# A change to a kernel

A Trainium2 kernel in Tile. Each change is traced through the code before it is run; then its result is given, and at the end why.

## The inputs

From the reference program:

~~~python
D_MODEL = 1024
BATCH = 1
SEQ = 256
DEPTH = 1
N_HEADS_A = 8
HEAD_DIM = 64
N_KV_GROUPS = 2
Q_PER_GROUP = N_HEADS_A // N_KV_GROUPS
D_ATTN = N_HEADS_A * HEAD_DIM
D_KV = N_KV_GROUPS * HEAD_DIM
CMP_BLOCK = 32
CMP_STRIDE = 16
CMP_HIDDEN = 256
SLC_BLOCK = 64
N_SELECT = 16
N_LOCAL = 2
WINDOW = 512
Q_CHUNK = 128
ATTN_SCALE = HEAD_DIM ** -0.5
NEG = -1e30
FORCE_SCORE = 1e4
D_RNN = D_MODEL
N_RNN_BLOCKS = 16
RNN_BLOCK = D_RNN // N_RNN_BLOCKS
CONV_WIDTH = 4
LRU_C = 8.0
D_FF = 4 * D_MODEL
EPS = 1e-6
IN_SIZES = (D_ATTN, D_KV, D_KV, D_KV, D_KV, D_KV, D_KV, N_HEADS_A * 3, D_RNN, D_RNN, D_MODEL, D_MODEL)
IN_SPLITS = tuple(int(v) for v in np.cumsum(IN_SIZES)[:-1])
D_IN = int(sum(IN_SIZES))
NA_HEADS = 8
NB_HEADS = 8
NB_KV_HEADS = 2
GRID_W = 64
NA_KH_MAX = 8
NA_KW = 16
WIN = 128
BLOCK = 128
ROPE_THETA = 10000.0
D_FF_2 = 2816
WIDTH_A = NA_HEADS * HEAD_DIM
WIDTH_BQ = NB_HEADS * HEAD_DIM
WIDTH_BKV = NB_KV_HEADS * HEAD_DIM
_drawn_inputs = setup_inputs
def setup_inputs(seed=0):
    out = dict(first_inputs(seed))
    for name, value in second_inputs(seed + 1).items():
        if name != "x":
            out[name + "_2"] = value
    return out
def setup_inputs(seed=0):
    import zlib
    import numpy as np
    out = dict(_drawn_inputs(seed))
    spreads = {}
    factors = {'norm1_w': 6.506,
     'cmp_pos_k': 8.0,
     'cmp_pos_v': 3.28,
     'conv_b': 3.733,
     'lru_b_a': 8.0,
     'lru_b_i': 8.0,
     'norm2_w': 2.992,
     'ffn1_norm_2': 6.591,
     'mix_norm_2': 8.0,
     'na_rpb_2': 6.469,
     'sink_logit_2': 8.0,
     'ffn2_norm_2': 7.382,
     'final_norm_2': 2.737}
    for name, (base, spread) in spreads.items():
        noise = np.random.default_rng([zlib.crc32(name.encode()), seed]).standard_normal(out[name].shape)
        drawn = base * np.exp(spread * noise) if base else spread * noise
        out[name] = __import__('jax').numpy.asarray(drawn.astype(out[name].dtype))
    for name, factor in factors.items():
        out[name] = (out[name] * factor).astype(out[name].dtype)
    return out
~~~

## The kernel

This version passes the check below. Parts that the changes do not touch are left out, as marked.

~~~python
import numpy as np
import concourse.bacc as bacc
import concourse.bass as bass
import concourse.tile as tile
from concourse import mybir
from concourse.bass_utils import run_bass_kernel_spmd
F32 = mybir.dt.float32
F32R = mybir.dt.float32r
AF = mybir.ActivationFunctionType
ALU = mybir.AluOpType
AX = mybir.AxisListType
P = 128
T = 256
D = 1024
KD = D // P
DFF1 = 4096
DFF2 = 2816
# ... lines 18 to 25 stand in the diff
        self.pieces = []
        self.loc = {}
        self.fresh = True
    def add(self, key, name, rows, cols):
        w = sum(n for _, n in cols)
        room = PIECE if len(self.pieces) > EARLY else PIECE // 2
        if self.fresh or not self.pieces or self.pieces[-1][0] + w > room:
            self.pieces.append([0, []])
            self.fresh = False
        p = self.pieces[-1]
        self.loc[key] = (len(self.pieces) - 1, p[0], w)
        p[1].append((name, rows, cols))
        p[0] += w
    def close(self):
        self.fresh = True
    def chunks(self):
        out, i, n = [], 0, len(self.pieces)
        while i < n:
            c = 1 if i < SINGLE else 2
# ... lines 45 to 58 left out
def _constants():
    p = np.arange(P)
    out = {}
    out["ident"] = np.eye(P)
# ... lines 63 to 111 left out
        parts.append(np.asarray(a[n][0]).reshape(16, P).T)
    w2k = np.asarray(a["cmp_k_w2"][0])
    w2v = np.asarray(a["cmp_v_w2"][0])
    for h in range(2):
        parts += [w2k[h * P:(h + 1) * P], w2k[h * P:(h + 1) * P]]
    for h in range(2):
        parts.append(w2v[h * P:(h + 1) * P])
    return first, np.ascontiguousarray(np.concatenate(parts, 1))
NVEC = 14 * 8
NVEC2 = 32 + 256 + 128
CONST = _constants()
CONST_1 = ("causal", "cmp_add", "cmp_ok", "kcmask", "vcmask", "sum2")
# ... lines 124 to 134 stand in the diff
    def buf(self, k):
        while len(self.bufs) <= k // 4:
            self.bufs.append(self.big(f"{self.name}_{len(self.bufs)}", F32R, (P, 2, 4, T)))
        return self.bufs[k // 4]
    def both(self, k):
        return self.buf(k)[:, :, k % 4, :]
    def tile(self, k):
        return [self.buf(k)[:, a, k % 4, :] for a in range(2)]
    def pair(self, p):
        q = 2 * p % 4
        return [self.buf(2 * p)[:, a, q:q + 2, :] for a in range(2)]
class Prog:
    def __init__(self, nc, tc, ctx_pools, d, dbg=None):
# ... lines 148 to 151 left out
        self.groups = []
        self.n_wide = 0
    def step(self, fn, blocks=()):
        for key, name, rows, cols in blocks:
            self.plan.add(key, name, rows, cols)
        self.steps.append((fn, [b[0] for b in blocks]))
    def prepare(self):
# ... lines 159 to 162 left out
        for ci, ch in enumerate(self.chunks):
# ... lines 164 to 167 left out
            for i in ch:
                self.chunk_of[i] = (ci, x)
# ... lines 170 to 173 left out
        self.n_dma = 0
        self.n_split = 0
        self.hi_ins = []
        self.lo_ins = []
        self.x_ins = []
        self.raw_ins = []
    def load_to(self, c):
        while self.n_dma <= min(c, len(self.chunks) - 1):
            ci = self.n_dma
            o, w = self.off[ci]
            if ci >= SINGLE or ci % (4 if ci < EARLY else 2) == 0:
                pool = "big" if ci < SINGLE else "raw"
# ... lines 186 to 194 stand in the diff
    def split_to(self, i):
        nc = self.nc
        while self.n_split <= min(i, len(self.plan.pieces) - 1):
            p = self.n_split
            ci, x = self.chunk_of[p]
            self.load_to(max(ci + 2, SINGLE))
            w = self.plan.pieces[p][0]
            src = self.raw[ci][:, x:x + w]
            hi = self.pools["whi"].tile([P, PIECE], F32R, tag="whi", name=f"whi{p}")
# ... lines 204 to 214 stand in the diff
            self.n_split += 1
    def wt(self, key):
        p, o, w = self.plan.loc[key]
        self.split_to(p + 2)
        hi, lo = self.split[p]
        return hi[:, o:o + w], lo[:, o:o + w]
    def behind(self, ins, before):
        self.tc.add_manual_dep(ins.ins, before.ins.name, mybir.DependencyInfo(mybir.DependencyClass.NoSync, mybir.DependencyReason.DATA),
                               reason="order")
        return ins
    def table(self, group, **kw):
        ins = self.nc.scalar.activation(**kw)
        if not self.groups or self.groups[-1][0] != group:
            self.groups.append((group, []))
        if len(self.groups) > 1:
            for before in self.groups[-2][1]:
# ... lines 231 to 236 stand in the diff
        return self.pools["big"].tile(list(shape), dt, tag="big", name=name)
    def tmp(self, name, dt=F32, n=512, tag="tmp"):
        return self.pools["tmp"].tile([P, n], dt, tag=tag, name=name)
    def small(self, shape, name, dt=F32):
        return self.pools["sm"].tile(list(shape), dt, tag="sm" + str(int(np.prod(shape[1:]))), name=name)
    def mm3(self, out, wh, wl, xh, xl, start, stop):
        mm = self.nc.tensor.matmul
        for r, (a, b) in enumerate(((xh, wh), (xh, wl), (xl, wh))):
            mm(out, a, b, start=start and r == 0, stop=stop and r == 2, skip_group_check=True)
# ... lines 246 to 252 stand in the diff
        mm(bank[:, :T], wl, x[:, 0, :], start=False, stop=stop, skip_group_check=True)
    def banks(self, name):
        out = []
        for nn in range(2):
            tag = WIDE[self.n_wide % len(WIDE)]
            self.n_wide += 1
            out.append(self.ps(tag, f"{name}_{nn}"))
        return out
    def fold(self, out, bs):
        for nn, b in enumerate(bs):
            o = out[:, nn * T:(nn + 1) * T]
            self.nc.scalar.activation(out=o, in_=b[:, T:], func=AF.Copy)
            self.nc.vector.tensor_tensor(out=o, in0=b[:, :T], in1=o, op=ALU.add)
    def split2(self, hi, lo, src, scale=1.0):
        nc = self.nc
        if isinstance(scale, float) and scale == 1.0:
            nc.scalar.activation(out=hi, in_=src, func=AF.Copy)
            nc.vector.tensor_tensor(out=lo, in0=src, in1=hi.bitcast(F32), op=ALU.subtract)
        else:
            nc.scalar.activation(out=hi, in_=src, func=AF.Copy, scale=scale)
            nc.vector.scalar_tensor_tensor(out=lo, in0=src, scalar=scale, in1=hi.bitcast(F32), op0=ALU.mult, op1=ALU.subtract)
    def fm(self, tag, name, nk, npair, x, evac, rows=None, cols=None, lead=2, hold=2, after=None):
# ... lines 275 to 277 left out
        def part(p, k0, k1):
            blocks = [((tag, k, n), name, rows(k), cols(n)) for k in range(k0, k1) for n in (2 * p, 2 * p + 1)]
            def fn():
                if k0 == 0:
                    st[p] = self.banks(f"{tag}_{p}")
                for k in range(k0, k1):
                    for nn in range(2):
                        wh, wl = self.wt((tag, k, 2 * p + nn))
                        self.mm_wide(st[p][nn], wh, wl, x(k), k == 0, k == nk - 1)
# ... lines 287 to 306 left out
def build(nc, tc, d, out, es, dbg=None):
    pools = {}
    def pool(name, bufs, space=None):
        kw = {"space": space} if space is not None else {}
        pools[name] = es.enter_context(tc.tile_pool(name=name, bufs=bufs, **kw))
# ... lines 312 to 326 left out
    G = Prog(nc, tc, pools, d, dbg)
    one = pools["one"]
    V = {}
    S = {}
    def keep(name, shape, dt=F32):
        t = one.tile(list(shape), dt, tag=name, name=name)
        S[name] = t
# ... lines 334 to 337 left out
    def constants(key, names):
        n = sum(CONST[k].shape[1] for k in names)
        t = one.tile([P, n], F32, tag="cst", name=key)
        o = 0
        for k in names:
            w = CONST[k].shape[1]
            S[k] = t[:, o:o + w]
            o += w
        return nc.sync.dma_start(out=t, in_=d[key])
    def both(name, shape, n=None):
        t = G.big(name, F32R, (P, 2) + tuple(shape))
        return t[:, 0], t[:, 1]
    def setup():
        hot = G.tmp("hot")
        nc.vector.memset(hot, 1.0)
        hb = G.ps("t", "hot")
        for n in (512, 384):
            nc.tensor.matmul(hb[:, :n], hot[:, :P], hot[:, :n], start=True, stop=True)
        warm = G.small((P, 1), "warm")
        nc.vector.memset(warm, 1.0)
        nc.scalar.activation(out=warm, in_=warm, func=AF.Sigmoid)
# ... lines 359 to 364 stand in the diff
        nc.sync.dma_start(out=vec, in_=d["vec"])
        for k in range(8):
            nc.sync.dma_start(out=res[:, k:k + 1, :], in_=d["x"][:, k:k + 1, :])
            G.load_to(k)
        vec2 = keep("vec2", (P, NVEC2))
        o = 0
        for k in _VEC:
            V[k] = vec[:, o:o + 8]
            o += 8
        V["pos"] = vec2[:, 0:32].rearrange("p (k j) -> p k j", k=2)
        V["w2k"] = vec2[:, 32:288].rearrange("p (h c) -> p h c", h=2)
        V["w2v"] = vec2[:, 288:416].rearrange("p (h c) -> p h c", h=2)
        S["u0"] = Parts(G.big, "u0")
        for k in range(8):
            h, l = S["u0"].tile(k)
            w = V["norm1"][:, k:k + 1]
            if k:
                hi = nc.scalar.activation(out=h, in_=res[:, k, :], func=AF.Copy, scale=w)
# ... lines 383 to 385 left out
            G.x_ins.append((hi, lo))
    def rstd_of(ss, name, n=2, add=EPS):
        v = G.small((P, n), "v_" + name)
        nc.vector.tensor_scalar(out=v, in0=ss, scalar1=1.0 / D, scalar2=add, op0=ALU.mult, op1=ALU.add)
        r = G.small((P, n), "rs_" + name)
        S["pow"] = nc.gpsimd.tensor_tensor(out=r, in0=v, in1=S["mhalf"][:, :n], op=ALU.pow)
        return r
    def sumsq_acc(key, p, src, scale=None):
        if p == 0:
            S[key] = pools["half"].tile([P, 512], F32, tag="half", name=key)
            dst = S[key]
        else:
            dst = G.tmp(f"{key}_{p}")
        if scale is None:
            nc.scalar.activation(out=dst, in_=src, func=AF.Square)
        else:
            for k in range(2):
                nc.scalar.activation(out=dst[:, k * T:(k + 1) * T], in_=src[:, k * T:(k + 1) * T], func=AF.Square,
                                     scale=scale[:, k:k + 1])
        if p:
            nc.vector.tensor_tensor(out=S[key], in0=S[key], in1=dst, op=ALU.add)
    def sumsq_cols(keys):
# ... lines 408 to 421 stand in the diff
    def two(rb):
        return rb[:, None, :].to_broadcast([P, 2, T])
    def pair(t, p):
        return t[:, 2 * p:2 * p + 2, :]
    def v2(b):
        return b.rearrange("p (k t) -> p k t", k=2)
    def norm_in(key, wkey, acc):
        def nxt(p):
            if p == 0:
                S[key] = Parts(G.big, key)
            for k in (2 * p, 2 * p + 1):
                G.split2(*S[key].tile(k), S["res"][:, k, :], V[wkey][:, k:k + 1])
            sumsq_acc(acc, p, pair(S["res"], p).rearrange("p k t -> p (k t)"))
        return nxt
    def norm_fin(acc, name, copy=False):
        with tc.high_priority():
            v = sumsq_cols([acc])[:, 0, :, 0]
            if copy:
                ss = G.small((P, 2), "ssc" + name)
                nc.vector.tensor_copy(ss, v)
                v = ss
            r = rstd_of(v, name)
            norm_row(r, name)
    def norm_row(r, name):
        S["col" + name] = r
        S["rb" + name] = bcast(r, name)
    G.step(setup)
    xu = lambda k: S["u0"].both(k)
    def norm0():
        G.behind(nc.sync.dma_start(out=keep("ident", (P, P)), in_=d["ident"]), G.raw_ins[9])
        for p in range(4):
            if p == 0:
# ... lines 454 to 463 stand in the diff
        nc.vector.tensor_tensor(out=v2(kv), in0=v2(b), in1=two(S["rbA"]), op=ALU.mult)
        S["cmpA"] = G.big("cmpA", shape=(P, 4, 512))
        src = S["cmpA"][:, 0:2, :].rearrange("p g (k t) -> p g k t", k=2)
        S["cmp_src"] = src
        kv3 = kv.rearrange("p (k t) -> p k t", k=2)
        for g in range(2):
            nc.gpsimd.dma_start(out=src[0:64, g], in_=kv3[64 * g:64 * g + 64])
            S["kv_ins"] = nc.gpsimd.dma_start(out=src[64:128, g, :, 0:T - 1], in_=kv3[64 * g:64 * g + 64, :, 1:T])
    HALF = (slice(0, 64), slice(64, 128))
    def put_q(q, t):
        for s in range(2):
            own, other = HALF[s], HALF[1 - s]
# ... lines 476 to 484 left out
    def ev_q(p, b):
        if p == 0:
            S["q"] = G.big("q_1", F32R, (P, 2, 4, T))
        t = G.tmp(f"q{p}")
        nc.vector.scalar_tensor_tensor(out=v2(t), in0=v2(b), scalar=-0.125, in1=two(S["rbA"]), op0=ALU.mult, op1=ALU.mult)
        put_q(lambda s: S["q"][:, s, 2 * p:2 * p + 2, :], v2(t))
    def ev_k(p, b):
        t = G.big("k_1", F32R, (P, 2048))
        S["kh"] = t[:, 0:1024].rearrange("p (s b t) -> p s b t", s=2, b=2)
        S["kl"] = t[:, 1024:2048].rearrange("p (s b t) -> p s b t", s=2, b=2)
        t = G.tmp("k_sb")
        nc.vector.tensor_tensor(out=v2(t), in0=v2(b), in1=two(S["rbA"]), op=ALU.mult)
# ... lines 497 to 504 stand in the diff
        S["vh"], S["vl"] = (t[:, 768 * a:768 * a + 768].rearrange("p (i b c) -> p i b c", i=2, b=2) for a in range(2))
        for v in (S["vh"], S["vl"]):
            nc.gpsimd.memset(v[:, :, :, 64:128].bitcast(F32), 0.0)
        gts = keep("gates", (P, 2, 24))
        hc = G.small((P, 2), "halfcol")
        nc.vector.tensor_scalar(out=hc, in0=S["colA"], scalar1=0.5, scalar2=None, op0=ALU.mult)
        banks = [G.ps("g", f"vg{i}") for i in range(2)]
        for k in range(8):
            wh, wl = G.wt(("vg", k))
            xh, xl = S["u0"].tile(k)
            for i in range(2):
                sl = slice(i * P, (i + 1) * P)
                G.mm3(banks[i][:, :280], wh, wl, xh[:, sl], xl[:, sl], k == 0, k == 7)
        for i in range(2):
            for br in range(2):
                h, l = (S[key][:, i, br].rearrange("p (u c) -> p u c", u=3)[:, 0:3:2, :] for key in ("vh", "vl"))
                src = banks[i][:, br * P:(br + 1) * P].rearrange("p (g c) -> p g c", g=2)
                G.split2(h, l, src, S["colA"][:, i:i + 1])
            nc.scalar.activation(out=gts[:, i, :], in_=banks[i][:, 256:280], func=AF.Tanh, scale=hc[:, i:i + 1])
        nc.vector.tensor_scalar(out=gts, in0=gts, scalar1=1.0, scalar2=0.5, op0=ALU.add, op1=ALU.mult)
# ... lines 525 to 534 left out
    def cmp_x():
        t = G.big("cmpB", F32R, (P, 2, 16, 64))
        S["cxs"] = t
        for kv in range(2):
# ... lines 539 to 544 left out
            pos = V["pos"][:, kv, None, :, None].to_broadcast([P, 2, 16, 1])
            G.split2(h[:, :, :, 15:16], l[:, :, :, 15:16], pos)
    def cmp_w1(q):
        kv, j0 = q // 4, 4 * (q % 4)
        def fn():
# ... lines 550 to 552 left out
            for j in range(j0, j0 + 4):
                w = G.wt(("cw1", kv, j))
                for r in range(2):
                    nc.tensor.matmul(b[:64, :], S["cxs"][:, kv, j, :], w[r], start=j == 0 and r == 0, stop=j == 15 and r == 1,
                                     skip_group_check=True)
# ... lines 558 to 561 left out
        G.step(fn, [(("cw1", kv, j), ("cmp_k_w1", "cmp_v_w1")[kv], [(j * P, P)], [(0, T)]) for j in range(j0, j0 + 4)])
    def cmp_hT():
# ... lines 564 to 574 left out
        for g in range(2):
            nc.vector.tensor_tensor(out=h3[:, :, g, 0:15], in0=h3[:, :, g, 0:15], in1=pos.to_broadcast([P, 4, 15]), op=ALU.add)
    def cmp_fin():
# ... lines 578 to 580 left out
        nc.vector.scalar_tensor_tensor(out=u, in0=u, scalar=1.0, in1=hid, op0=ALU.add, op1=ALU.mult)
        nc.scalar.activation(out=u, in_=u, func=AF.Tanh, scale=float(np.sqrt(2.0 / np.pi)))
        nc.vector.scalar_tensor_tensor(out=hid, in0=u, scalar=1.0, in1=hid, op0=ALU.add, op1=ALU.mult)
    def cmp_w2():
        hid = S["cmp_hid"]
        rep = G.tmp("cmp_rep")[:, :256].rearrange("p (h r c) -> p h r c", h=2, r=4)
        nc.vector.tensor_copy(rep, hid[:, 1, :, None, :].to_broadcast([P, 2, 4, 32]))
# ... lines 588 to 590 left out
        for ht in range(2):
            nc.tensor.matmul(b[:, 64:128], rep[:, ht].rearrange("p r c -> p (r c)"), V["w2v"][:, ht, :],
                             start=ht == 0, stop=ht == 1, skip_group_check=True)
        kc = b[:, 0:32].rearrange("p (s n) -> p s n", s=2)
        kl = G.small((P, 32), "kcl").rearrange("p (s n) -> p s n", s=2)
# ... lines 596 to 598 left out
        nc.vector.tensor_tensor(out=vc.rearrange("p (s c) -> p s c", s=8), in0=b[:, None, 64:128].to_broadcast([P, 8, 64]),
                                in1=S["vcmask"][:, :, None].to_broadcast([P, 8, 64]), op=ALU.mult)
# ... lines 601 to 607 left out
    def cmp_attn():
        b = G.ps("s", "cmps")
        for i in range(2):
            for j in range(4):
                for s in range(2):
                    o = i * 256 + j * 64 + s * 32
                    nc.tensor.matmul(b[:, o:o + 32], S["q"][:, s, j, i * P:(i + 1) * P], S["kc"][:, s, :], start=True, stop=True,
                                     skip_group_check=True)
        t = G.tmp("cmpt", n=256)
        b3 = b.rearrange("p (a u n) -> p a u n", u=2, n=16)
        nc.vector.tensor_tensor(out=t.rearrange("p (a n) -> p a n", n=16), in0=b3[:, :, 0, :],
                                in1=S["cmp_add"].rearrange("p (a n) -> p a n", n=16), op=ALU.add)
        nc.vector.tensor_tensor(out=t.rearrange("p (a n) -> p a n", n=16), in0=t.rearrange("p (a n) -> p a n", n=16),
                                in1=b3[:, :, 1, :], op=ALU.add)
        t3 = t.rearrange("p (a n) -> p a n", n=16)
        mx = G.small((P, 16), "cmpm")
        nc.vector.tensor_reduce(out=mx, in_=t3, axis=AX.X, op=ALU.min)
        nc.vector.tensor_tensor(out=t3, in0=t3, in1=mx[:, :, None].to_broadcast([P, 16, 16]), op=ALU.subtract)
        G.table("exp", out=t, in_=t, func=AF.Exp, scale=-1.0)
        nc.vector.tensor_tensor(out=t, in0=t, in1=S["cmp_ok"], op=ALU.mult)
        sm = G.small((P, 16), "cmpsum")
        nc.vector.tensor_reduce(out=sm, in_=t3, axis=AX.X, op=ALU.add)
        nc.vector.tensor_scalar(out=sm, in0=sm, scalar1=1e-20, scalar2=None, op0=ALU.max)
        rc = G.small((P, 16), "cmprc")
        nc.vector.reciprocal(rc, sm)
        f = G.small((P, 16), "cmpf")
# ... lines 634 to 637 left out
        nc.vector.tensor_tensor(out=t3, in0=t3, in1=f[:, :, None].to_broadcast([P, 16, 16]), op=ALU.mult)
        pt = G.ps("t", "cmppt")
        for i in range(2):
            nc.tensor.transpose(pt[:, i * P:(i + 1) * P], t[:, i * P:(i + 1) * P], S["ident"])
        G.split2(S["pch"], S["pcl"], pt[:, :T])
    def scores2(name, q, kh, kl):
        bs = [G.ps("s", f"S{name}{s}") for s in range(2)]
        for s in range(2):
            for i in range(2):
                o = slice(i * T, i * T + T)
                nc.tensor.matmul(bs[s][:, o], q(s, i), kh(s), start=True, stop=False, skip_group_check=True)
                nc.tensor.matmul(bs[s][:, o], q(s, i), kl(s), start=False, stop=True, skip_group_check=True)
        return bs
    def softmax(name, segs, post):
        n = len(segs)
        nm = G.small((P, n), "nm" + name)
        for c, (t, b, mask, on_act) in enumerate(segs):
            nc.vector.tensor_tensor_reduce(out=t, in0=b, in1=mask, scale=1.0, scalar=3e38, op0=ALU.add, op1=ALU.min,
                                           accum_out=nm[:, c:c + 1])
        fin = post(nm)
        sm = G.small((P, n), "sm" + name)
        for c, (t, b, mask, on_act) in enumerate(segs):
            G.table("exp", out=t, in_=t, func=AF.Exp, scale=-1.0, bias=nm[:, c:c + 1], accum_out=sm[:, c:c + 1])
        f = fin(sm)
        for c, (t, b, mask, on_act) in enumerate(segs):
            if on_act:
                nc.scalar.activation(out=t, in_=t, func=AF.Copy, scale=f[:, c:c + 1])
            else:
                nc.vector.tensor_scalar(out=t, in0=t, scalar1=f[:, c:c + 1], scalar2=None, op0=ALU.mult)
    def probs_T(name, tiles, dst):
        for s in range(2):
            pt = G.ps("t", f"pt{name}{s}")
            ts = tiles(s)
            for e, t in enumerate(ts):
                nc.tensor.transpose(pt[:, e * P:(e + 1) * P], t, S["ident"])
# ... lines 673 to 677 left out
    def nsa_scores(u, j):
# ... lines 679 to 686 left out
        for s in range(2):
            for o, i, keys in parts:
                nc.tensor.matmul(o(s), qs(s, i), keys(kh[:, s]), start=True, stop=False, skip_group_check=True)
                nc.tensor.matmul(o(s), qs(s, i), keys(kl[:, s]), start=False, stop=True, skip_group_check=True)
# ... lines 691 to 700 left out
        def fin(sm):
            f = G.small((P, 2 * n), "f" + nm_)
# ... lines 703 to 708 left out
    def nsa_T(br, j):
# ... lines 710 to 712 left out
        else:
            w = S[f"at1{j}"]
# ... lines 715 to 719 left out
    def nsa_pv(br, p):
# ... lines 721 to 724 left out
        for kb in range(2):
            for s in range(2):
                for a, x in TERMS:
                    pt = S["pt", br][s][x].rearrange("p (j t) -> p j t", j=2)
                    nc.tensor.matmul(o[:, :, P:] if kb else o, vs[a][:, kb, br, 64 * s:64 * s + 128], pt[:, :, T:] if kb else pt[:, :, :T],
                                     start=br + kb + s + a + x == 0, stop=br + kb + s == 3 and x == 1, skip_group_check=True)
    def nsa_cmp_pv(j):
        o = S["o1"][:, (j % 2) * T:(j % 2) * T + T]
        for a, x in ((S["vch"], S["pch"]), (S["vcl"], S["pch"]), (S["vch"], S["pcl"])):
            nc.tensor.matmul(o, a[:, j * P:(j + 1) * P], x, start=False, stop=False, skip_group_check=True)
    def nsa_out(p):
        G.split2(*(pair(S["q"][:, a], p) for a in range(2)), v2(S["o1"]))
    def rnn_prep():
        pr = keep("rp", (P, 4, 8))
        cc, ta, tb, tc_ = (pr[:, i, :] for i in range(4))
        G.behind(nc.gpsimd.tensor_scalar(out=ta, in0=V["lam"], scalar1=-1.0, scalar2=None, op0=ALU.mult), S["pow"])
        nc.vector.tensor_tensor(out=tb, in0=ta, in1=V["lam"], op=ALU.min)
        G.table("sigmoid", out=tc_, in_=tb, func=AF.Sigmoid, scale=-1.0)
        G.table("sigmoid", out=tb, in_=tb, func=AF.Sigmoid)
        nc.vector.reciprocal(tc_, tc_)
        nc.gpsimd.tensor_tensor(out=tb, in0=tb, in1=tc_, op=ALU.mult)
        w = G.small((P, 8), "sp_w")
        z = G.small((P, 8), "sp_z")
        z2 = G.small((P, 8), "sp_z2")
        nc.gpsimd.tensor_scalar(out=w, in0=tb, scalar1=2.0, scalar2=None, op0=ALU.add)
# ... lines 750 to 753 left out
        for k in (17, 15, 13, 11, 9, 7, 5, 3, 1):
            nc.gpsimd.tensor_scalar(out=w, in0=w, scalar1=1.0 / k, scalar2=None, op0=ALU.add)
# ... lines 756 to 758 left out
        nc.gpsimd.tensor_tensor(out=cc, in0=w, in1=ta, op=ALU.add)
        S["cc"] = cc
    def ev_xr(p, b):
# ... lines 762 to 764 left out
        t2 = G.tmp(f"xr{p}")
        nc.vector.tensor_tensor(out=v2(t2), in0=v2(b), in1=two(S["rbA"]), op=ALU.mult)
        x2 = v2(t2)
        for tt in range(2):
            t = 2 * p + tt
            nc.scalar.activation(out=xc[:, t, :], in_=x2[:, tt, :], func=AF.Identity, scale=V["conv3"][:, t:t + 1],
                                 bias=V["conv_b"][:, t:t + 1])
            for s in range(1, 4):
                nc.vector.scalar_tensor_tensor(out=xc[:, t, s:], in0=x2[:, tt, :T - s], scalar=V[f"conv{3 - s}"][:, t:t + 1],
                                               in1=xc[:, t, s:], op0=ALU.mult, op1=ALU.add)
# ... lines 775 to 777 left out
    def lru(p):
        def fn():
            if p == 0:
                S["ra"], S["rt"] = G.big("ra"), G.big("rt")
            for t in (2 * p, 2 * p + 1):
                b = G.ps("s", f"lru{t}")
                for m in range(2):
                    wh, wl = G.wt(("lru", t, m))
                    G.mmx(b[:, m * T:(m + 1) * T], wh, wl, S["xcp"].both(t), m == 0, True)
                G.table("sigmoid", out=S["ra"][:, t, :], in_=b[:, :T], func=AF.Sigmoid, bias=V["b_a"][:, t:t + 1])
                ig = G.tmp(f"ig{t}")
                G.table("sigmoid", out=ig[:, :T], in_=b[:, T:], func=AF.Sigmoid, bias=V["b_i"][:, t:t + 1])
                nc.scalar.activation(out=S["rt"][:, t, :], in_=S["ra"][:, t, :], func=AF.Tanh, scale=S["cc"][:, t:t + 1])
# ... lines 791 to 797 left out
    def rnn_exp():
        for p in range(4):
            for t in (2 * p, 2 * p + 1):
                G.table("exp", out=S["ra"][:, t, :], in_=S["ra"][:, t, :], func=AF.Exp, scale=S["cc"][:, t:t + 1])
            sq = G.tmp(f"asq{p}")
            nc.scalar.activation(out=v2(sq), in_=pair(S["ra"], p), func=AF.Square)
            nc.vector.scalar_tensor_tensor(out=pair(S["rt"], p), in0=v2(sq), scalar=1.0, in1=pair(S["rt"], p), op0=ALU.add,
                                           op1=ALU.mult)
    def rnn_sqrt():
        for h in range(2):
            sl = slice(4 * h, 4 * h + 4)
            G.table("sqrt", out=S["rt"][:, sl, :], in_=S["rt"][:, sl, :], func=AF.Sqrt, scale=-1.0)
# ... lines 810 to 812 left out
    def rnn_gelu():
        for h in range(2):
            sl = slice(4 * h, 4 * h + 4)
            G.table("gelu", out=S["rg"][:, sl, :], in_=S["rg"][:, sl, :], func=AF.Gelu_apprx_tanh)
    def rnn_scan(p):
        sl = slice(2 * p, 2 * p + 2)
        if p == 0:
            S["rnn"] = Parts(G.big, "rnn")
        for t in (2 * p, 2 * p + 1):
            nc.vector.tensor_tensor_scan(S["xc"][:, t, :], S["ra"][:, t, :], S["xc"][:, t, :], 0.0, ALU.mult, ALU.add)
        nc.vector.tensor_tensor(out=S["rg"][:, sl, :], in0=S["xc"][:, sl, :], in1=S["rg"][:, sl, :], op=ALU.mult)
        G.split2(*S["rnn"].pair(p), S["rg"][:, sl, :])
    def ev_tanh(key):
        def ev(p, b):
            if p == 0:
# ... lines 828 to 834 stand in the diff
        queue.append(("s", 0, j_))
        if j_:
            queue.append(("t", 1, j_ - 1))
        queue += [("s", 1, j_), ("t", 0, j_)]
    queue.append(("t", 1, 3))
    values = [(br, j) for j in (1, 3) for br in range(2)]
    def take():
        kind, br, j = queue.pop(0)
        G.step(lambda: (nsa_scores if kind == "s" else nsa_T)(br, j))
    def take_values():
        br, j = values.pop(0)
        if br:
            G.step(lambda: [nsa_cmp_pv(e) for e in (j - 1, j)])
        G.step(lambda: nsa_pv(br, j // 2))
        if br:
            G.step(lambda: nsa_out(j // 2))
    def fm1(tag, cols, p, ev, pool="g"):
        if isinstance(cols, int):
            c0 = cols
            cols = lambda n: [(c0 + n * P, P)]
        def fn():
            b = G.ps(pool, f"{tag}{p}")
# ... lines 857 to 863 stand in the diff
        rows = (("kcvc", lambda n: [((512, 640)[n], P)]), ("q", lambda n: [(n * 64, 64), (256 + n * 64, 64)]))
        def fn():
            S["kcvc"], S["q0"] = G.ps("g", "kcvc0"), G.ps("s", "q0")
            for k in range(8):
                ws = [(S[key][:, nn * T:(nn + 1) * T], *G.wt((tag, k, nn)), nn) for key, tag in (("kcvc", "kcvc"), ("q0", "q"))
                      for nn in range(2)]
                x = xu(k)
                for o, wh, wl, nn in ws:
                    for a in range(2):
                        nc.tensor.matmul(o, wh, x[:, a, :], start=k + nn + a == 0, stop=False, skip_group_check=True)
                for o, wh, wl, nn in ws:
                    nc.tensor.matmul(o, wl, x[:, 0, :], start=False, stop=k == 7, skip_group_check=True)
        G.step(fn, [((tag, k, n), W1, [(k * P, P)], cols(n)) for k in range(8) for tag, cols in rows for n in range(2)])
# ... lines 877 to 881 left out
    def merge(tag, wa, wb, ka, kb, xa, xb, rows_a, rows_b):
        done = []
        def mm(p, sfx, nk, x, key):
            b = G.ps("g", f"{tag}{sfx}{p}")
            for k in range(nk):
                for nn in range(2):
                    wh, wl = G.wt((tag + sfx, k, 2 * p + nn))
                    G.mmx(b[:, nn * T:(nn + 1) * T], wh, wl, x(k), k == 0 and nn == 0, k == nk - 1)
            t = pair(S[key], p)
            nc.vector.scalar_tensor_tensor(out=t, in0=t, scalar=1.0, in1=v2(b), op0=ALU.add, op1=ALU.mult)
        def fin(p):
# ... lines 893 to 895 left out
            nc.vector.tensor_tensor(out=t, in0=t, in1=pair(S["tgb"], p), op=ALU.add)
            G.split2(*S[tag].pair(p), t)
        def branch(p, sfx):
            w, nk, x, rows = ((wa, ka, xa, rows_a), (wb, kb, xb, rows_b))[sfx == "b"]
            G.step(lambda: mm(p, sfx, nk, x, "tg" + sfx),
# ... lines 901 to 907 left out
    PARTS_1 = {
        "pv": lambda n: take_values(), "q": lambda p: fm1("q", lambda n: [(n * 64, 64), (256 + n * 64, 64)], p, ev_q, "s"),
        "k": lambda p: fm1("k", lambda n: [((768, 1024)[n], P)], 0, ev_k), "vg": lambda p: vg_step(),
        "xr": lambda p: fm1("xr", 1304, p, ev_xr), "ga": lambda p: fm1("ga", 3352, p, ga), "gr": lambda p: fm1("gr", 2328, p, ev_gr),
        "gb": lambda p: fm1("gb", 4376, p, gb), "cw": cmp_w1, "lru": lru, "scan": lambda p: G.step(lambda: rnn_scan(p)),
        "ma": lambda p: m1(p, "a"), "mb": lambda p: m1(p, "b"), "at": lambda n: [take() for _ in range(n)]}
    STEPS_1 = {"q_fin": lambda: ev_q(0, S["q0"]), "norm": norm0, "kv_fin": kcvc_fin, "cst": set_consts, "prep": rnn_prep, "cmp_x": cmp_x, "cmp_hT": cmp_hT, "cmp_fin": cmp_fin, "cmp_w2": cmp_w2, "cmp_attn": cmp_attn,
               "exp": rnn_exp, "sqrt": rnn_sqrt, "bt": rnn_bt, "gelu": rnn_gelu}
    first()
    for w in ORDER_1.split():
# ... lines 918 to 921 left out
    def add_res(p, bs, fac):
        for nn, b in enumerate(bs):
            r = S["res"][:, 2 * p + nn, :]
            for a in range(2):
                nc.vector.scalar_tensor_tensor(out=r, in0=b[:, a * T:(a + 1) * T], scalar=fac, in1=r, op0=ALU.mult, op1=ALU.add)
# ... lines 927 to 931 left out
    def xof(key):
        return lambda k: S[key].both(k)
    out_proj("wo", "w_out", xof("m1"), 0.5, norm_in("u1", "norm2", "acc1"))
# ... lines 935 to 942 left out
    def fm_norm(tag, name, npair, x, evac, fin):
        st = {}
        def part(p, k0, k1, post=None):
            blocks = [((tag, k, n), name, [(k * P, P)], [(n * P, P)]) for k in range(k0, k1) for n in (2 * p, 2 * p + 1)]
            def fn():
                if k0 == 0:
                    st[p] = G.banks(f"{tag}_{p}")
                for k in range(k0, k1):
                    for nn in range(2):
                        wh, wl = G.wt((tag, k, 2 * p + nn))
                        G.mm_wide(st[p][nn], wh, wl, x(k), k == 0, k == 7)
# ... lines 954 to 964 left out
    fm_norm("w1", "mlp_w1", 16, xof("u1"), ev_mlp, lambda: norm_fin("acc1", "A", True))
    def ev_mlp2(p, bs):
# ... lines 967 to 975 left out
        sumsq_acc("acc1", p, flat)
        sumsq_acc("acc2", p, flat, V["final"][:, 2 * p:2 * p + 2])
    G.fm("w2", "mlp_w2", 32, 4, xof("hid"), ev_mlp2, lead=0)
    def norm_fin2():
        ss = G.small((P, 4), "ss2")
        nc.vector.tensor_copy(ss.rearrange("p (a i) -> p a i", a=2), sumsq_cols(["acc1", "acc2"])[:, :, :, 0])
        r3 = rstd_of(ss[:, 0:2], "f3")
        m = G.small((P, 2), "m2")
# ... lines 984 to 992 left out
    def ffn(tag, wg, wu, x, fin):
        st = {}
        def part(p, k0, k1, side, post=None):
            name = (wg, wu)[side]
            blocks = [((tag, side, k, n), name, [(k * P, P)], [(n * P, P)]) for k in range(k0, k1)
                      for n in (2 * p, 2 * p + 1)]
            def fn():
                if k0 == 0:
                    st[p, side] = G.banks(f"{tag}{side}_{p}")
                for k in range(k0, k1):
                    for nn in range(2):
                        wh, wl = G.wt((tag, side, k, 2 * p + nn))
                        G.mm_wide(st[p, side][nn], wh, wl, x(k), k == 0, k == 7)
# ... lines 1006 to 1034 left out
    nin = norm_in("u3", "mix", "acc1")
# ... lines 1036 to 1041 left out
    def bias_load():
# ... lines 1043 to 1053 left out
        G.behind(nc.gpsimd.dma_start(out=sk, in_=d["rows"][0, 0:8].partition_broadcast(P)), S["kv_ins"])
    def bias_mask():
        S["nab"] = []
        for hh, raw in enumerate(S["nar"]):
            nb = G.big(f"nab{hh}", shape=(P, 4, 6, 64))
            S["nab"].append(nb)
            nc.vector.tensor_tensor(out=nb.rearrange("p h e j -> p (h e) j"), in0=S["nacol"][:, None, :].to_broadcast([P, 24, 64]),
                                    in1=raw[:, :, ::-1], op=ALU.subtract)
    def mix_fin():
        norm_fin("acc1", "A")
# ... lines 1064 to 1080 left out
    def rope_tile(name, b, scale):
        t = G.tmp("rt" + name)[:, :T]
        nc.scalar.activation(out=t, in_=b, func=AF.Copy, scale=scale)
# ... lines 1084 to 1088 left out
        nc.vector.tensor_tensor(out=t, in0=t, in1=u, op=ALU.add)
# ... lines 1090 to 1096 left out
    def z2(tag, c, p, ev, cols=None, ks=(0, 8), post=None, pool="g"):
        cols = cols or (lambda n: [(c + n * P, P)])
        k0, k1 = ks
        def fn():
            if k0 == 0:
                S[tag, p] = G.ps(pool, f"{tag}{p}")
            b = S[tag, p]
            for k in range(k0, k1):
                for nn in range(2):
                    wh, wl = G.wt((tag, k, 2 * p + nn))
                    G.mmx(b[:, nn * T:(nn + 1) * T], wh, wl, x3(k), k == 0 and nn == 0, k == 7)
# ... lines 1108 to 1111 left out
        G.step(fn, [((tag, k, n), W2, [(k * P, P)], cols(n)) for k in range(k0, k1) for n in (2 * p, 2 * p + 1)])
    def va():
# ... lines 1114 to 1121 left out
        for k in range(8):
            xh, xl = S["u3"].tile(k)
            for c in range(2):
                wh, wl = G.wt(("va", k, c))
                for i in range(2):
                    sl = slice(i * P, (i + 1) * P)
                    G.mm3(banks[i][c][:, :320], wh, wl, xh[:, sl], xl[:, sl], k == 0, k == 7)
        for i in range(2):
            col = S["colA"][:, i:i + 1]
            b0, b1 = (banks[i][c][:, :320].rearrange("p (h c) -> p h c", c=64) for c in range(2))
            for u, j0, nh, src in ((0, 0, 3, b0[:, 0:5:2]), (1, 0, 2, b0[:, 1:5:2]), (1, 2, 2, b1[:, 0:3:2]), (0, 3, 1, b1[:, 1:2])):
                h, l = (S[key][:, i, j0:j0 + nh, 128 * u:128 * u + 64] for key in ("vah", "val"))
                G.split2(h, l, src, col)
            h, l = (S[key][:, i].rearrange("p (u c) -> p u c", u=3)[:, 0:3:2, :] for key in ("vbh", "vbl"))
            G.split2(h, l, b1[:, 3:5], col)
    def kb():
        bk = G.ps("g", "kb")
        for k in range(8):
            wh, wl = G.wt(("kb", k))
            G.mmx(bk[:, :T], wh, wl, x3(k), k == 0, k == 7)
# ... lines 1142 to 1147 left out
    def na_scores(j):
# ... lines 1149 to 1153 left out
        def post(nm):
            def fin(sm):
                f = G.small((P, 4), "f" + nm_)
# ... lines 1157 to 1160 left out
    def gq_scores(j):
        nm_ = f"b{j}"
        bs = scores2(nm_, lambda s, i: S["qb"][:, s, j, i * P:(i + 1) * P], lambda s: S["kbh"][:, s, :], lambda s: S["kbl"][:, s, :])
        sk = S["sink"].rearrange("p (s j) -> p s j", s=2)[:, :, j:j + 1].to_broadcast([P, 2, 2])
        def post(nm):
            m3 = nm.rearrange("p (s i) -> p s i", s=2)
            nc.vector.scalar_tensor_tensor(out=m3, in0=sk, scalar=-1.0, in1=m3, op0=ALU.mult, op1=ALU.min)
            es = G.small((P, 4), "es" + nm_)
            nc.vector.tensor_tensor(out=es.rearrange("p (s i) -> p s i", s=2), in0=m3, in1=sk, op=ALU.add)
            nc.scalar.activation(out=es, in_=es, func=AF.Exp)
            def fin(sm):
                nc.vector.tensor_tensor(out=es, in0=es, in1=sm, op=ALU.add)
                f = G.small((P, 4), "f" + nm_)
# ... lines 1174 to 1182 left out
    def b2_values(kind, j):
# ... lines 1184 to 1188 left out
        for kb in range(2):
            for s in range(2):
                for a, x in TERMS:
                    v = (S["vah"], S["val"])[a][:, kb, j] if kind == "a" else (S["vbh"], S["vbl"])[a][:, kb]
                    nc.tensor.matmul(o, v[:, 64 * s:64 * s + 128], pts[s][x][:, kb * T:(kb + 1) * T], start=kb + s + a + x == 0,
                                     stop=kb + s == 2 and x == 1, skip_group_check=True)
# ... lines 1195 to 1198 left out
    def ev_g2(key):
        def ev(p, b):
            if p == 0:
                S[key] = G.big(key + "2")
            t = pair(S[key], p)
            nc.vector.scalar_tensor_tensor(out=t, in0=v2(b), scalar=0.5, in1=two(S["rbA"]), op0=ALU.mult, op1=ALU.mult)
            nc.scalar.activation(out=t, in_=t, func=AF.Tanh)
# ... lines 1206 to 1216 left out
    PARTS_2 = {
# ... lines 1218 to 1220 left out
        "ga": lambda p: z2("ga2", 2304, p, g2a), "gb": lambda p: z2("gb2", 3328, p, g2b),
# ... lines 1222 to 1226 left out
    G.step(lambda: constants("cst2", CONST_2))
# ... lines 1228 to 1233 left out
    out_proj("wo2", "w_out_2", xof("m2"), 0.5, norm_in("u4", "ffn2", "acc1"))
    def to_tok():
# ... lines 1236 to 1240 left out
        for i in range(2):
            for hh in range(2):
                b = G.ps("t", f"htok{i}{hh}")
                for k in range(4):
                    nc.tensor.transpose(b[:, k * P:(k + 1) * P], S["res"][:, 4 * hh + k, i * P:(i + 1) * P], S["ident"])
                nc.scalar.activation(out=ht[:, i, hh * 512:(hh + 1) * 512], in_=b, func=AF.Copy)
    ffn("f2", "ffn2_w_gate_2", "ffn2_w_up_2", xof("u4"), lambda: norm_fin("acc1", "A"))
    G.step(to_tok)
    fs = {}
    def last(hh, k0, k1):
        c0 = hh * 512
        end = k1 == 22
        def fn():
            if hh == 0 and k0 == 0:
                fs["ss"] = G.small((P, 6), "ssf")
            if k0 == 0:
                fs[hh] = [G.ps("g", f"ld{hh}{i}") for i in range(2)]
            ws = {k: G.wt(("ld", hh, k)) for k in range(k0, k1)} if end else None
            for k, i in ([(k, i) for i in range(2) for k in range(k0, k1)] if end else [(k, i) for k in range(k0, k1) for i in range(2)]):
                wh, wl = ws[k] if end else G.wt(("ld", hh, k))
                sl = slice(i * P, (i + 1) * P)
                xh, xl = S["hid"].tile(k)
                G.mm3(fs[hh][i], wh, wl, xh[:, sl], xl[:, sl], k == 0, k == 21)
                if k == 21:
                    added(hh, i)
        G.step(fn, [(("ld", hh, k), "ffn2_w_down_2", [(k * P, P)], [(c0, 512)]) for k in range(k0, k1)])
    def added(hh, i):
# ... lines 1268 to 1271 left out
        for sl in half if hh else (slice(0, 512),):
            nc.vector.scalar_tensor_tensor(out=y[:, sl], in0=fs[hh][i][:, sl], scalar=0.5, in1=y[:, sl], op0=ALU.mult, op1=ALU.add)
        if hh == 0:
            nc.scalar.activation(out=t, in_=y, func=AF.Square, scale=1.0 / 32.0, accum_out=ss[:, 0:1])
            nc.vector.tensor_scalar(out=ss[:, 0:1], in0=ss[:, 0:1], scalar1=EPS, scalar2=None, op0=ALU.add)
# ... lines 1277 to 1279 left out
        nc.scalar.activation(out=t[:, a], in_=y[:, a], func=AF.Square, scale=1.0 / 32.0, accum_out=ss[:, 1:2])
        nc.vector.tensor_tensor_reduce(out=t[:, b], in0=y[:, b], in1=y[:, b], scale=1.0 / D, scalar=0.0, op0=ALU.mult, op1=ALU.add,
                                       accum_out=ss[:, 2:3])
        e, r = G.small((P, 1), f"sse{i}"), G.small((P, 1), f"rs_last{i}")
        nc.vector.tensor_tensor(out=e, in0=ss[:, 0:1], in1=ss[:, 1:2], op=ALU.add)
        nc.vector.tensor_tensor(out=e, in0=e, in1=ss[:, 2:3], op=ALU.add)
        nc.gpsimd.tensor_tensor(out=r, in0=e, in1=S["mhalf"][:, 0:1], op=ALU.pow)
        z = S["htok"][:, i, 0:512]
        nc.scalar.activation(out=z, in_=z, func=AF.Copy, scale=r)
# ... lines 1289 to 1292 left out
    for hh in range(2):
        for k0, k1 in ((0, 2), (2, 6), (6, 10), (10, 14), (14, 18), (18, 22)):
            last(hh, k0, k1)
    return G, S
def run_steps(G, dump=None):
# ... lines 1298 to 1302 left out
def program(dbg=None):
# ... lines 1304 to 1307 left out
    d = {"x": dram("in_x_dram", (P, KD, T)), "vec": dram("in_vec_dram", (P, NVEC)), "vec2": dram("in_vec2_dram", (P, NVEC2)), "ident": dram("in_ident_dram", (P, P)),
         "cst1": dram("in_cst1_dram", _group(CONST_1).shape), "cst2": dram("in_cst2_dram", _group(CONST_2).shape),
# ... lines 1310 to 1318 left out
def host_arrays(a, plan):
# ... lines 1320 to 1330 left out
    vec, vec2 = _vectors(a)
    xT = np.asarray(a["x"])[0].T.reshape(KD, P, T).transpose(1, 0, 2)
    return {"in_x_dram": np.ascontiguousarray(xT), "in_vec_dram": vec, "in_vec2_dram": vec2,
            "in_ident_dram": CONST["ident"], "in_cst1_dram": _group(CONST_1), "in_cst2_dram": _group(CONST_2),
# ... lines 1335 to 1339 left out
~~~

## The check

Each version is built for the chip and then run in the instruction-level simulator with its race detector on. The run must end, and the outputs must be finite and agree with the reference within bounds. A version can fail by a data race, a semaphore race, a deadlock, NaN or inf, wrong values, a read of memory that it has not written, or a refusal by the build. The simulator fills memory that was never written with NaN and refuses most reads of bytes that still belong to an earlier tile. Tile gives a tile its slot at its first write; tiles of one tag take their slots in the order in which the code first writes them, while other ready work may be reordered; a deadlock over slots is found when the kernel is built.

## Change 1, to the kernel above

~~~diff
--- before.py
+++ after.py
@@ -18,8 +18,9 @@
 EPS = 1e-6
 LOW = -float(2.0 ** 100)
 PIECE = 1024
-EARLY = 8
-SINGLE = 12
+TIED = 8
+EARLY = 12
+SINGLE = 14
 WIDE = ("g", "g", "g", "s", "s", "o")
 class Plan:
     def __init__(self):
@@ -124,11 +125,12 @@
 CONST_2 = ("band", "nacol", "cos", "sin", "rot")
 def _group(names):
     return np.ascontiguousarray(np.concatenate([CONST[n] for n in names], 1))
-ORDER_1 = """norm cst xr0 kv_fin q_fin k0 q1 cmp_x ga0 cw0 vg0 cw1 xr1 cw2 at1 ga1 cw3 prep cw4 xr2 cw5 at1 ga2 cw6 cw7 gr0 cmp_hT cmp_fin
-cmp_w2 xr3 cmp_attn at2 ga3 at1 lru0 lru1 gr1 lru2 lru3 at1 gr2 at1 gr3 pv0 at1 exp sqrt bt at1 gelu gb0 pv0 at1 scan0 at1
+ORDER_1 = """norm cst xr0 kv_fin q_fin k0 q1 cmp_x ga0 cw0 vg0 cw1 xr1 cw2 at1 ga1 cw3 prep cw4 xr2 cw5 at1 ga2 cw6 cw7 xr3 cmp_hT cmp_fin
+cmp_w2 gr0 cmp_attn at2 lru0 lru1 ga3 at1 lru2 lru3 at1 gr1 at1 gr2 pv0 at1 gr3 exp sqrt bt at1 gelu gb0 pv0 at1 scan0 at1
 scan1 gb1 gb2 scan2 at2 scan3 gb3 at1 mb0 at1 mb1 pv0 at1 mb2 pv0 mb3 ma0 ma1 ma2 ma3"""
 ORDER_2 = """qs0 qs1 qe0 qe1 nb ka0 ka1 va at1 qb0 at1 qb1 at2 kb at3 ga0 at3 ga1 at3 ga2 at3 ga3 at3 gb0 at2 gb1 at2 gb2 at1
 ma0 gb3 ma1 mb0 ma2 mb1 ma3 mb2 mb3"""
+NORM_AT = (3, 6)
 class Parts:
     def __init__(self, big, name):
         self.big, self.name, self.bufs = big, name, []
@@ -186,9 +188,9 @@
                 t = self.pools[pool].tile([P, 2 * PIECE], F32, tag=pool, name=f"raw{ci}")
             else:
                 t = self.raw[ci - 1][:, PIECE // 2 if ci < EARLY else PIECE:]
-            queue = self.nc.sync if ci else self.nc.scalar
+            queue = self.nc.sync if ci > 2 else self.nc.scalar
             self.raw_ins.append(queue.dma_start(out=t[:, :w], in_=self.d["ws"][o:o + P * w].rearrange("(p w) -> p w", p=P)))
-            if ci > 1:
+            if ci not in (0, 3):
                 self.behind(*self.raw_ins[:-3:-1])
             self.raw[ci] = t
             self.n_dma += 1
@@ -204,11 +206,11 @@
             lo = self.pools["wlo"].tile([P, PIECE], F32R, tag="wlo", name=f"wlo{p}")
             self.hi_ins.append(nc.scalar.activation(out=hi[:, :w], in_=src, func=AF.Copy))
             self.lo_ins.append(nc.vector.tensor_tensor(out=lo[:, :w], in0=src, in1=hi[:, :w].bitcast(F32), op=ALU.subtract))
-            if p < EARLY:
+            if p < TIED:
                 if p:
                     self.behind(self.hi_ins[p], self.x_ins[p][0])
                 self.behind(self.lo_ins[p], self.x_ins[p][1])
-                if p + 1 < EARLY:
+                if p + 1 < TIED:
                     self.behind(self.x_ins[p + 1][0], self.hi_ins[p])
                     self.behind(self.x_ins[p + 1][1], self.lo_ins[p])
             self.split[p] = (hi, lo)
@@ -231,6 +233,9 @@
                 self.behind(ins, before)
         self.groups[-1][1].append(ins)
         return ins
+    def tanh(self, **kw):
+        have = self.groups[-1][0] if self.groups else "sqrt"
+        return self.table("exp" if have == "sqrt" else have, **kw)
     def ps(self, tag, name):
         return self.pools[tag].tile([P, 512], F32, tag=tag, name=name)
     def big(self, name, dt=F32, shape=(P, 8, T)):
@@ -246,7 +251,8 @@
     def mmx(self, out, wh, wl, x, start, stop):
         mm = self.nc.tensor.matmul
         for r, (a, b) in enumerate(((wh, x[:, 0, :]), (wh, x[:, 1, :]), (wl, x[:, 0, :]))):
-            mm(out, a, b, start=start and r == 0, stop=stop and r == 2, skip_group_check=True)
+            ins = mm(out, a, b, start=start and r == 0, stop=stop and r == 2, skip_group_check=True)
+        return ins
     def mm_wide(self, bank, wh, wl, x, start, stop):
         mm = self.nc.tensor.matmul
         mm(bank.rearrange("p (a t) -> p a t", a=2), wh, x, start=start, stop=False, skip_group_check=True)
@@ -359,6 +365,7 @@
         ones = keep("ones", (P, 2))
         nc.vector.memset(ones, 1.0)
         nc.vector.memset(keep("mhalf", (P, 2)), -0.5)
+        nc.gpsimd.tensor_tensor(out=G.small((P, 2), "warm_p"), in0=ones, in1=S["mhalf"], op=ALU.pow)
         res = G.big("res")
         S["res"] = res
         vec = keep("vec", (P, NVEC))
@@ -408,14 +415,14 @@
         b = G.ps("t", "ssq_" + keys[0])
         v = b[:, :len(keys) * 4].rearrange("p (a i c) -> p a i c", a=len(keys), i=2)
         for a, key in enumerate(keys):
-            nc.vector.tensor_tensor(out=S[key][:, :T], in0=S[key][:, :T], in1=S[key][:, T:], op=ALU.add)
+            S["fold_ins"] = nc.vector.tensor_tensor(out=S[key][:, :T], in0=S[key][:, :T], in1=S[key][:, T:], op=ALU.add)
             for i in range(2):
-                nc.tensor.matmul(v[:, a, i, :], S[key][:, i * P:(i + 1) * P], S["ones"], start=True, stop=True)
+                S["ssq_ins", i] = nc.tensor.matmul(v[:, a, i, :], S[key][:, i * P:(i + 1) * P], S["ones"], start=True, stop=True)
         return v
     def bcast(col, name):
         b = G.ps("t", "bc_" + name)
         for i in range(2):
-            nc.tensor.transpose(b[:, i * P:(i + 1) * P], col[:, i:i + 1].to_broadcast([P, P]), S["ident"])
+            S["bc_ins", i] = nc.tensor.transpose(b[:, i * P:(i + 1) * P], col[:, i:i + 1].to_broadcast([P, P]), S["ident"])
         r = one.tile([P, T], F32, tag="rb_" + name[:1], name="rb_" + name)
         nc.scalar.activation(out=r, in_=b[:, :T], func=AF.Copy)
         return r
@@ -454,10 +461,15 @@
                 S["acc1"] = pools["half"].tile([P, 512], F32, tag="half", name="acc1")
             sq = G.tmp(f"sq{p}") if p else S["acc1"]
             ins = nc.scalar.activation(out=v2(sq), in_=pair(S["res"], p), func=AF.Square)
-            G.behind(ins, G.hi_ins[8])
+            G.behind(ins, (G.x_ins[7][0], G.x_ins[7][0], G.hi_ins[7], G.hi_ins[8])[p])
             if p:
-                nc.vector.tensor_tensor(out=S["acc1"], in0=S["acc1"], in1=sq, op=ALU.add)
+                G.behind(G.hi_ins[6 + p], ins)
+                add = nc.vector.tensor_tensor(out=S["acc1"], in0=S["acc1"], in1=sq, op=ALU.add)
+                G.behind(add, (G.x_ins[7][1], G.lo_ins[7], G.lo_ins[8])[p - 1])
+                if p < 3:
+                    G.behind(G.lo_ins[6 + p], add)
         norm_fin("acc1", "A")
+        G.behind(G.lo_ins[9], S["fold_ins"])
     def kcvc_fin():
         b = S["kcvc"]
         kv = G.tmp("kv_sb")
@@ -497,8 +509,8 @@
         put_k(lambda s: S["kh"][:, s], lambda s: S["kl"][:, s], v2(t))
     W1 = "w_in"
     def set_consts():
-        G.behind(nc.sync.dma_start(out=S["vec2"], in_=d["vec2"]), G.raw_ins[11])
-        G.behind(constants("cst1", CONST_1), G.raw_ins[11])
+        G.behind(nc.sync.dma_start(out=S["vec2"], in_=d["vec2"]), G.raw_ins[13])
+        G.behind(constants("cst1", CONST_1), G.raw_ins[13])
     def vg():
         t = G.big("v_1", F32R, (P, 2048))
         S["kc"] = t[:, 1536:1600].rearrange("p (s c) -> p s c", s=2)
@@ -828,7 +840,7 @@
                 S[key] = G.big(key)
             t = pair(S[key], p)
             nc.vector.tensor_tensor(out=t, in0=v2(b), in1=two(S["rbA"]), op=ALU.mult)
-            nc.scalar.activation(out=t, in_=t, func=AF.Tanh, scale=0.5)
+            G.tanh(out=t, in_=t, func=AF.Tanh, scale=0.5)
         return ev
     queue = []
     for j_ in range(4):
@@ -857,7 +869,10 @@
             for k in range(8):
                 for nn in range(2):
                     wh, wl = G.wt((tag, k, 2 * p + nn))
-                    G.mmx(b[:, nn * T:(nn + 1) * T], wh, wl, xu(k), k == 0 and nn == 0, k == 7)
+                    ins = G.mmx(b[:, nn * T:(nn + 1) * T], wh, wl, xu(k), k == 0 and nn == 0, k == 7)
+                if tag == "xr" and p == 0 and k in NORM_AT:
+                    for i in range(2):
+                        G.behind(S[("ssq_ins", "bc_ins")[NORM_AT.index(k)], i], ins)
             ev(p, b)
         G.step(fn, [((tag, k, n), W1, [(k * P, P)], cols(n)) for k in range(8) for n in (2 * p, 2 * p + 1)])
     def first():
~~~

### Trace

1. Hunks in diff order.
 - Constants: `TIED = 8`, `EARLY = 12`, `SINGLE = 14`. They touch piece widths, chunk grouping, and the `big`/`raw` tiles of the weight stream.
 - `ORDER_1`: `xr3` moves up to the old place of `gr0`, `gr0` follows `cmp_w2`, and `lru0 lru1` precede `ga3 at1`. `gr1`, `gr2` and `gr3` shift. `NORM_AT` is new.
 - `load_to`: chunks 0 to 2 go on the scalar queue, and order edges are added for all but 0 and 3.
 - `split_to`: ties only for p < 8.
 - `tanh`: puts a Tanh in a table group. `mmx` returns its last matmul.
 - `setup`: a gpsimd pow into `warm_p`, tag `sm2`.
 - `sumsq_cols`, `bcast`: record instructions.
 - `norm0`: squares and adds are interleaved with splits 7 to 9 by order edges.
 - `set_consts`: behind `raw_ins[13]`.
 - `ev_tanh`: uses `G.tanh`.
 - `fm1`: ssq and bc transposes placed behind matmuls of `xr0`.

2. Piece widths. `room = PIECE if len(self.pieces) > EARLY else PIECE // 2`. In `first`, each k adds four blocks of 128 = 512 columns, so pieces 0 to 7 are 512 wide. `xr0` adds 256 per k, so pieces 8 to 11 are two k each, 512 wide. At length 12 the room is still 512 and piece 11 is full, so piece 12 is opened. At length 13 the room is 1024. Piece 12 is the first that may reach 1024, and it is not below `EARLY`. `k0` adds 2048 columns: pieces 12 and 13.

3. Can a view run past its raw tile? Chunks 0, 4 and 8 open a 2048-column tile. Chunks 1, 2, 3 take `self.raw[ci - 1][:, PIECE // 2:]`, offsets 512, 1024, 1536, each 512 wide, ending at 2048. Chunk 12 opens a tile (`12 % 2 == 0`), and 13 starts at 1024 and ends at 2048. Chunk 14 opens in `raw`. Nothing overlaps. The `big` tiles of the stream are 0, 4, 8, 12, four in all; before they were 0, 4, 8, 10, also four.

4. Is the last of them held longer in trace order? `split_to(p + 2)` at piece 11 (k=6 of `xr0`) splits piece 13. Previously piece 9, the end of `xr0`, split piece 11. Both end inside `xr0`, before `cmpA`. The lookahead in the `raw` pool, `max(ci + 2, SINGLE)`, stays two chunks beyond the one in use.

5. Do the indexed lists exist? At the end of `first`, `wt` of piece 7 calls `split_to(9)`, so `hi_ins[0..9]` and `lo_ins[0..9]` exist. `norm0` uses `hi_ins[6 + p]` up to 9 and `lo_ins[9]`: exactly enough. `raw_ins[13]` exists, since the first split calls `load_to(14)`.

6. Load queues. For ci=1, `self.raw_ins[:-3:-1]` is (1, 0), both scalar; ci=2 gives (2, 1), scalar. For ci=3 no edge, as its predecessor is on the other queue. For ci=4, (4, 3), both sync. The chunks of one tile are disjoint columns, and their readers are synchronised by Tile, not by queue order.

7. ACT order in `norm0`. The edges give x7, sq0 and sq1 behind x7, then `hi_ins[7]` behind sq1. sq2 is behind hi7, `hi_ins[8]` behind sq2, sq3 behind hi8, `hi_ins[9]` behind sq3. DVE: add1 behind x7's lo, `lo_ins[7]` behind add1, add2 behind lo7, lo8 behind add2, add3 behind lo8, then fold, then `lo_ins[9]`. Cross edges: add1 needs sq1, lo7 needs hi7, add2 needs sq2, lo8 needs hi8, add3 needs sq3, lo9 needs hi9. All point from earlier to later in this interleaving. Is there a way back? sq1 needs a `tmp` slot, and the earlier tenant is `hot`; the squares read only `res`. No weight piece is read by a square. Acyclic.

8. Slots in that chain: `whi9` waits at most for a matmul of an earlier piece. Those matmuls need pieces up to 8, whose splits wait for sq1 and sq2 only. raw8 or raw12 may wait for raw0 or raw4, released by splits 0 to 7, none of which needs the norm's result.

9. PE edges. For k=3 `NORM_AT.index(3)` is 0, so `ssq_ins` wait for the k=3 matmul of `xr0`; for k=6 `bc_ins` wait for k=6. Does k=3 need the norm? It needs piece 9: hi9 behind sq3, lo9 behind `S["fold_ins"]`. The fold is a DVE add ahead of the ssq matmul, so it does not need PE. k=6 needs piece 11, split by ACT and DVE with no edge to `rb`. Its `g` bank is taken before `ev`, and only `ev_xr` reads `rbA`. The transposes need `ident`, a sync DMA behind `raw_ins[9]`, which waits for no matmul of `xr0`. The `t` bank is used in the order hot, ssq, bc, with no other tenant between. No cycle. Both keys are written by `norm_fin` in `norm`, before `xr0`.

10. Are the interleaved PE writes harmful to the `xr0` sum? The ssq and bc results lie in a `t` bank and the sum in a `g` bank. By the Trainium skill's PSUM page, `first_mm` clears bits only in its own bank and quadrants, so the open group keeps its bits.

11. `warm_p`: `ones` and `mhalf` are written by VectorE memsets just before, and all operands are in SBUF, legal for GpSimd. 1 to the power -0.5 is 1, finite. The result is never read, so the `sm2` slot frees after the write.

12. `tanh`. With no group, `have` is "sqrt" and the group becomes "exp". Otherwise it joins the current group. Each `table` call adds edges only to earlier-traced instructions of the previous group. The backward edges of steps 7 and 9 all lie before the first Tanh, so no loop forms. After `gelu`, `gb0` runs in group "gelu". If Tanh is not in that set the ScalarE page says a compiler pass puts in a load before an activation that needs one, so the value is unaffected. The func and scale stay as before.

13. `ORDER_1` items. xr0..3, ga0..3, gr0..3 and lru0..3 each occur once. `at` counts: two before `cmp_attn`, then 2+1+1+1 = 5 before `pv0` and one after it before `exp`. The old order has 2+1+1+1 = 5 before `pv0` and one after. So `pv0` meets the same queue state. `xr3` precedes all `lru`. `gr3` precedes `gelu`, which reads all of `rg`. `ga3` precedes `ma0`. All producers stay ahead of readers.

14. Slots under the new order. `rg` is now first written later, which loosens the pool. `ra` and `rt` come before the fifth `at`. The queue is s00, s10, t00, s01, t10, so `at10` is still live at `lru0`, beside `xcp`. Is `at10` a `big` tile, and is there a free slot? The lines that allocate it and those that set the pool's bufs are left out. In the old order, `at11` was also live with `ra`, `rt` and `rg`, but after `lru3` had used up `xcp`. This place stays open as a possible slot deadlock; nothing printed shows one.

15. `set_consts`: vec2 and cst1 sit behind `raw_ins[13]`. Chunks 12 and 13 need neither, and `vec2` is first read in `cmp_x`, after `cst` in trace order. Tile tracks that read, so it is at most delayed.

16. Weighing. The riskiest additions are the backward edges onto the splits and the norm matmuls. They close because `lo_ins[9]` waits for `fold_ins`, not for the ssq matmul, and k=6 needs only splits. The remaining doubt is slot pressure at `lru0`. The forecast is a pass.

Verdict before the run: it passes the check (chance of passing: 84 in 100).

### Result

The version passed the check.

## Why change 1 passed

A near version read memory that it had not written, or went out of bounds:

~~~text
RuntimeError: Attempt to read data for sbuf tensor pt000h_1393 (id: 178) accessed memory that's partially uninitialized
~~~

From that version to this one:

~~~diff
--- before.py
+++ after.py
@@ -127,5 +127,5 @@
     return np.ascontiguousarray(np.concatenate([CONST[n] for n in names], 1))
 ORDER_1 = """norm cst xr0 kv_fin q_fin k0 q1 cmp_x ga0 cw0 vg0 cw1 xr1 cw2 at1 ga1 cw3 prep cw4 xr2 cw5 at1 ga2 cw6 cw7 xr3 cmp_hT cmp_fin
-cmp_w2 gr0 cmp_attn at2 lru0 lru1 ga3 at1 lru2 lru3 gr1 at1 gr2 pv0 at1 gr3 exp sqrt bt at1 gelu gb0 pv0 at1 scan0 at1
+cmp_w2 gr0 cmp_attn at2 lru0 lru1 ga3 at1 lru2 lru3 at1 gr1 at1 gr2 pv0 at1 gr3 exp sqrt bt at1 gelu gb0 pv0 at1 scan0 at1
 scan1 gb1 gb2 scan2 at2 scan3 gb3 at1 mb0 at1 mb1 pv0 at1 mb2 pv0 mb3 ma0 ma1 ma2 ma3"""
 ORDER_2 = """qs0 qs1 qe0 qe1 nb ka0 ka1 va at1 qb0 at1 qb1 at2 kb at3 ga0 at3 ga1 at3 ga2 at3 ga3 at3 gb0 at2 gb1 at2 gb2 at1
~~~

The change reorders `ORDER_1`. `pv0` pops its own list `values` and does not look at `queue`, so whether its inputs are written depends on how many `at` takes stand before it. The queue begins s00, s10, t00, s01, t10, s11, t01, s02, t11. The first `take_values` pops (0, 1) and runs `nsa_pv(0, 0)`, whose matmuls read both j halves of `S["pt", br][s][x]`. So t01, the seventh take, must come first.

This version takes 1+1+2+1+1+1 = 7 before the first `pv0`, as the old order did. The deciding text is `lru2 lru3 at1 gr1 at1 gr2 pv0`. The second `pv0` needs t11, the ninth, and nine have run. The third needs t03, the fifteenth, and fifteen have run. The fourth follows the sixteenth.

The near version has `lru2 lru3 gr1 at1 gr2 pv0`, six takes. Its first `pv0` comes before t01, so the j = 1 half has no writer yet. The message calls `pt000h` "partially uninitialized". The name likely means branch 0, pair 0, s 0, hi; the lines that allocate it are left out. The rule comes from the code's queue and the message: Tile orders accesses as traced and cannot supply a writer that is traced later.

On a chip. No chip run of this version is shown, and a pass in the simulator leaves that open.

The trace in hindsight. The forecast was right. Step 13 decided it: seven takes before the first `pv0` in both orders. It closed by equality with the old order, without naming t01 as the seventh item.

Step 8 is false in "whose splits wait for sq1 and sq2 only". By `G.behind(G.lo_ins[6 + p], add)`, `lo_ins[7]` and `lo_ins[8]` also wait for the adds of p = 1 and 2. Its conclusion stands, since those adds need no matmul. Step 12 is too broad in "Otherwise it joins the current group": by `"exp" if have == "sqrt" else have`, a Tanh that follows a "sqrt" group opens a new "exp" group. The edges still point only to earlier-traced instructions, so that step's conclusion stands too.

The result settles step 14's doubt: the build found no slot deadlock at `lru0`. That step and step 8's remark on raw8 and raw12 rested on left-out pool sizes.

To carry over. When an order string that drives queue pops is rearranged, number the queue items and check, at each consuming step, that every producer it reads has already been popped.
